# A change to a kernel

A Trainium2 kernel in raw Bass. Each change is traced through the code before it is run; then its result is given, and at the end why.

## The inputs

From the reference program:

~~~python
D_MODEL = 1024
BATCH = 1
SEQ = 512
DEPTH = 2
PLE_DIM = 256
N_EVEN = (DEPTH + 1) // 2
N_ODD = DEPTH // 2
RG_WIDTH = 512
RG_BLOCKS = 8
RG_BLOCK = RG_WIDTH // RG_BLOCKS
RG_CONV = 4
RG_C = 8.0
ML_HEADS = 4
ML_HEAD_DIM = 128
ML_WIDTH = ML_HEADS * ML_HEAD_DIM
ML_CONV = 4
ML_CHUNK = 64
HY_IN = 2 * RG_WIDTH + 4 * ML_WIDTH + 2 * ML_HEADS
HY_MIX = RG_WIDTH + ML_WIDTH
AT_HEADS = 16
AT_KV_HEADS = 4
AT_HEAD_DIM = 64
WINDOW = 128
ROPE_THETA = 10000.0
AT_QKV = (AT_HEADS + 2 * AT_KV_HEADS) * AT_HEAD_DIM
FF_DIM = 3 * D_MODEL
FF_CONV = 3
EPS = 1e-6
N_MIXERS = 4
MACARON_W = 0.5
D_FF = 2816
ROPE_BASE = 10000.0
REL_BUCKETS = 32
REL_MAX_DIST = 128
MLA_HEADS = 16
MLA_Q_RANK = 384
MLA_KV_RANK = 256
MLA_NOPE = 64
MLA_ROPE = 32
MLA_V = 64
MLA_Q_BLOCK = 128
RWKV_HEAD = 64
RWKV_HEADS = D_MODEL // RWKV_HEAD
RWKV_DECAY_LORA = 64
RWKV_A_LORA = 64
RWKV_GATE_LORA = 160
RWKV_GN_EPS = 64e-5
MOBA_HEADS = 16
MOBA_HEAD_DIM = D_MODEL // MOBA_HEADS
MOBA_BLOCK = 256
def setup_inputs(seed=0):
    out = dict(first_inputs(seed))
    for name, value in second_inputs(seed + 1).items():
        if name != "x":
            out[name + "_2"] = value
    return out
def setup_inputs(seed=0):
    import zlib
    import numpy as np
    out = dict(_drawn_inputs(seed))
    spreads = {}
    factors = {'norm_ple': 4.528,
     'rg_b_a': 8.0,
     'rg_b_x': 8.0,
     'ml_conv_b': 6.232,
     'at_q_norm': 8.0,
     'at_k_norm': 8.0,
     'at_sinks': 4.555,
     'ff_conv_b': 3.777,
     'mla_q_norm_2': 8.0,
     'mla_kv_norm_2': 4.984,
     'rwkv_wd1_2': 5.166,
     'rwkv_wd2_2': 4.75,
     'rwkv_a0_2': 4.839,
     'rwkv_gn_w_2': 12.382,
     'rwkv_gn_b_2': 29.003,
     'rwkv_k_k_2': 2.773,
     'rwkv_r_k_2': 3.326}
    for name, (base, spread) in spreads.items():
        noise = np.random.default_rng([zlib.crc32(name.encode()), seed]).standard_normal(out[name].shape)
        drawn = base * np.exp(spread * noise) if base else spread * noise
        out[name] = jnp.asarray(drawn.astype(out[name].dtype))
    for name, factor in factors.items():
        out[name] = (out[name] * factor).astype(out[name].dtype)
    return out
~~~

## The kernel

This version passes the check below. Parts that the changes do not touch are left out, as marked.

~~~python
from contextlib import ExitStack
import numpy as np
import concourse.bass as bass
from concourse import mybir
F32 = mybir.dt.float32
I32 = mybir.dt.int32
ALU = mybir.AluOpType
ACT = mybir.ActivationFunctionType
AX = mybir.AxisListType.X
P = 128
T = 512
NB = T // P
# ... lines 13 to 15 left out
GROUPS = 24
# ... lines 17 to 75 left out
FFN_BLOCKS = GROUPS * 24
TILES = -(-(AT["end"][2] + 2 * FFN_BLOCKS) // TILE)
QUARTERED = {1: FF1, 4: FF1, 6: FF2, 8: FF2, 9: FF2, 11: FF2}
CONVOLVED = (1, 4)
DOWNS = {1: FF1, 4: FF1, 6: FF2, 8: FF2, 9: FF2, 11: FF2}
PARTS = ("P1", "P2", "P6", "P5", "P7", "P4", "P3")
PARTS_TAKEN = ("P6", "P7", "P5", "P4", "P3")
LAST_PARTS = ("P1", "P2", "P6", "P7", "P4", "P5", "P3")
LAST = DB // 2 - 1
HY_PARTS = {"conv": (0, 96), "gates": (160, 8), "v": (168, 32), "o": (128, 32), "g": (96, 32)}
HY_PRODUCTS = {"conv": 0, "gates": 12, "v": 14, "o": 18, "g": 22}
# ... lines 87 to 93 left out
def stream():
    tiles, place, skipped, plain = [], {}, 0, None
    for name, _, _, blocks in STAGES:
        w, n = AT[name][2], int("".join(c for c in name if c.isdigit()) or -1)
        if name == f"up{n}" and n in QUARTERED:
            for p in range(QUARTERED[n]):
                of = []
                for b in range(TILE * p, TILE * p + TILE):
                    at = w + skipped + (48 * (b // 24) + b % 24 if n in CONVOLVED else b)
# ... lines 103 to 108 left out
        elif name == f"down{n}" and n in DOWNS:
            ff = DOWNS[n]
            for q in range(DB // 2):
                for c, (k, nk) in enumerate(chunks(ff)):
                    of = []
                    for e in range(2):
                        at = w + skipped + (2 * q + e) * ff + k
                        if n in CONVOLVED:
# ... lines 117 to 120 left out
            if n in CONVOLVED:
# ... lines 122 to 165 left out
    return sum(what is None for what, _ in STREAM[:n + 1])
def down_parts(n):
    tiles = len(chunks(DOWNS[n]))
    order = []
    for q in range(LAST):
        whole = ("P1", "P2") if q == 0 and n in CONVOLVED else ()
        order += [(tiles * q + c, what) for what in whole for c in range(tiles)]
        order += [(tiles * q + c, what) for c in range(tiles) for what in PARTS if what not in whole]
    if n in CONVOLVED:
        return order + [(tiles * LAST + c, what) for c in range(tiles) for what in LAST_PARTS]
    return order + [(tiles * LAST + c, what) for what in LAST_PARTS for c in range(tiles)]
def up_parts(ff):
    first = [(p, what) for what in ("P1", "P2") for p in range(2)]
    first += [(0, what) for what in ("P3", "P5", "P6", "P7", "P4")] + [(1, what) for what in PARTS[2:]]
    return first + [(p, what) for p in range(2, ff) for what in PARTS]
def sum_buffers():
    place, before, last, turn = {}, {}, {}, 0
    for name, p in QUARTER_NAMES:
        n = int("".join(c for c in name if c.isdigit()))
        if name.startswith("down") and n not in CONVOLVED and p == len(chunks(DOWNS[n])) * (LAST + 1) - 1:
# ... lines 186 to 198 left out
def normed_count(n, k, half):
    return DB + 2 * DB * (n - 1) + DB * half + norm_order(n, half).index(k) + 1
def of_norm(n):
    return 1 + 2 * (n - 1) if n else 0
def part_order():
    part, taken, copied = {}, {}, {}
    for n, ff in QUARTERED.items():
        up, down = f"up{n}", f"down{n}"
        if n in CONVOLVED:
# ... lines 208 to 228 left out
        for t, what in down_parts(n):
# ... lines 230 to 236 left out
def ada_block(g):
    n, first = divmod(g, GROUPS)
# ... lines 239 to 293 left out
def build(nc, io):
    with ExitStack() as ctx:
        def sb(name, *shape):
            return ctx.enter_context(nc.sbuf_tensor(name, [P, *shape], F32))
        names = {}
        def S(name):
            if name not in names:
                names[name] = ctx.enter_context(nc.semaphore(name))
            return names[name]
# ... lines 303 to 322 left out
        bank = [ctx.enter_context(nc.psum_tensor(f"bank{b}", [P, T], F32)) for b in range(8)]
# ... lines 324 to 330 left out
        def pbank(m):
            return bank[m % 4]
        def sbank(s):
            return bank[4 + s % 4]
# ... lines 335 to 345 left out
        UPDATE = {1: "hy_out", 2: "down1", 3: "ple2", 4: "at_out", 5: "down4", 6: "ple5", 7: "down6",
                  8: "mla_out", 9: "down8", 10: "down9", 11: "rw_out", 12: "down11"}
        def update(n, k):
            return AT[UPDATE[n]][0] + k + (2 if k >= 6 else 0)
        def ple_gate(n, j):
            return AT[f"ple{n}"][0] + (j if j < AHEAD else 2 * j - AHEAD)
        def ple_half(n, at):
            return ple_gate(n, 6) + 2 * at
        norm_bank = bank[7]
        def half_bank(n, half):
            return bank[7 if half == 0 else 6 if n in (3, 7, 10) else 2]
        ROOT, RSTD = SM[:, 88:92], SM[:, 92:96]
        part_full, part_taken, part_copied = S("part_full"), S("part_taken"), S("part_copied")
        weight_sums = S("weight_sums")
        def part_is_full(eng, name, p, what):
            eng.wait_ge(part_full, PART[name, p, what] + 1)
        def part_is_taken(eng, name, p, what):
            eng.wait_ge(part_taken, TAKEN[name, p, what] + 1)
        def part_is_copied(eng, name, p, what):
            eng.wait_ge(part_copied, COPIED[name, p, what] + 1)
        def tile_landed(eng, n):
            eng.wait_ge(landed[n % RING], 16 * landings(n))
        def tile_weights(n):
            return ring[:, n % RING, :].rearrange("p (b c) -> p b c", c=P)
        def sums_of(name, p):
            x = (D[:, 5:9, :], B[:, 20:24, :], D[:, 0:4, :])[SUM_BUFFER[name, p]]
            return x.rearrange("p s (i c) -> p s i c", c=P)
        HALF = T // 2
        b_halves = B.rearrange("p a (e t) -> p (a e) t", t=HALF)
        tm_halves = TM.rearrange("p a (e t) -> p (a e) t", t=HALF)
        d_halves = D.rearrange("p a (e t) -> p (a e) t", t=HALF)
        h_halves = H.rearrange("p a (e t) -> p (a e) t", t=HALF)
        half0, half1 = slice(0, HALF), slice(HALF, T)
        def up_sums(which):
            return b_halves[:, 28 + 4 * which:32 + 4 * which, :]
        def down_sums(ff, which):
            return b_halves[:, which * (ff // 2):(which + 1) * (ff // 2), :]
        def conv_down_sum(which, i):
            if which == 0:
                return h_halves[:, i, :]
            if which == 1:
                return b_halves[:, 28 + i, :]
            return h_halves[:, 12 + i, :] if i < 4 else d_halves[:, i - 4, :]
        def z_of(p):
            return D[:, p % 2, :]
        GATE, UPPER = D[:, 2, :], D[:, 3, :]
        def upper_of(p):
            return D[:, 3 + p % 2, :]
        def copy_of(what, p):
            return tm_halves[:, 2 * ("p1", "u2", "u3", "u4").index(what) + p % 2, :]
        def part_bank(what, beside=False):
            return bank[PARTS.index(what)][:, half1 if beside else half0]
        def x_updated(eng, n, k):
            name = UPDATE[n]
            if name.startswith("down") and int(name[4:]) in DOWNS:
                later = k // 2 == LAST
                part_is_taken(eng, name, k // 2, ("P5" if later else "P4") if k % 2 else "P3")
            elif name.startswith("ple"):
                eng.wait_ge(S("ple_added"), (DB + 2) * (n // 6) + k + 1 + (2 if k >= 6 else 0))
            else:
                done(eng, update(n, k))
        def quartered_before(n):
            return n > 0 and UPDATE[n].startswith("down")
        def x_order(n):
            return [k ^ 1 if quartered_before(n) else k for k in range(DB)]
        def last_halves(n):
            return [(6, 0), (7, 0), (7, 1), (6, 1)] if quartered_before(n) else [(6, 0), (7, 0), (6, 1), (7, 1)]
        def half_updated(eng, n, at):
            name = UPDATE[n]
            if quartered_before(n):
                part_is_taken(eng, name, LAST, ("P2", "P4", "P5", "P3")[at])
            elif name.startswith("ple"):
                eng.wait_ge(S("ple_added"), (DB + 2) * (n // 6) + 6 + at + 1)
            else:
                done(eng, AT[name][0] + 6 + at)
        def square_count(n, i):
            return (DB + 6 * (n - 1) if n else 0) + i + 1
        ada_landed = [S(f"ada_landed{j}") for j in range(2)]
        def ada_weights(g):
            return B[:, 6 * (g % 2):6 * (g % 2) + 6, :].rearrange("p a (b c) -> p (a b) c", c=P)
        def ada_sum(g):
            return (D[:, 9, :] if g % 3 == 2 else B[:, 12 + g % 3, :])[:, 0:3 * P]
        def ada_columns(g):
            return bank[7][:, 16:19]
        def ada_halves(p):
            return range(32 * p // 22, 32 * (p + 1) // 22) if p < 22 else range(0)
        def groups_done(p):
            return [h // 2 for h in ada_halves(p) if h % 2]
        def groups_after(p):
            return groups_done(p - 1) if p else []
        def hy_in(what, j=0):
            return AT["hy_in"][0] + HY_PRODUCTS[what] + j
        HY_SMALL = {}
        for what, heads in (("rg", range(8)), ("columns", (0,)), ("rows", range(8)), ("scores", (0, 1)), ("sums", (0,)),
                            ("scores", (2,)), ("sums", (1,)), ("square", (0,)), ("scores", (3,)), ("sums", (2,)),
                            ("square", (1,)), ("sums", (3,)), ("square", (2, 3))):
            for hd in heads:
                for part in range({"scores": NB, "sums": 2}.get(what, 1)):
                    HY_SMALL[what, hd, part] = len(HY_SMALL)
        def hy_small(what, hd=0, part=0):
            return AT["hy_in"][1] + HY_SMALL[what, hd, part]
        AT_ORDER = {}
        LAG = 3
        for w in range(16 + LAG + 1):
            for what, q in (("turned", w - LAG), ("output", w - LAG - 1)):
                if 0 <= q < 16:
                    for half in range(2):
                        AT_ORDER[what, 2 * q + half] = len(AT_ORDER)
        def at_probs(v):
            return (TM if v % 8 < 4 else D)[:, v % 4, :]
        def at_columns(what, w):
            o = 16 * ("max", "sum", "sink", "one").index(what) + 4 * (w % 4)
            return SM[:, o:o + 4]
        def at_scores(v):
            return AT["at"][0] + v
        def at_small(what, v):
            return AT["at"][1] + AT_ORDER[what, v]
        def gn_small(what, j):
            return AT["rw_g"][1] + {"sum": 0, "spread": 1}[what] + j
        def gn_gate(j):
            return AT["rw_g"][0] + j
        def at_in_small(what, b):
            s = AT["at_in"][1]
            return s + ((2 * b - 1 if b else 0) if what == "sum" else 2 * b + 2 - (b == 11))
        MLAG = 3
        def mla_scores(u):
            return bank[4 + u % 4]
        def mla_turned(u):
            return bank[u % 2]
        def mla_output(w):
            return bank[2 + w % 2][:, 0:P]
        def mla_probs(v):
            return (TM if v % 8 < 4 else D)[:, v % 4, 0:(v // 2 % NB + 1) * P]
        def mla_columns(what, w):
            o = 8 * ("max", "sum", "one").index(what) + 2 * (w % 4)
            return SM[:, o:o + 2]
        STEPS = [(c, g) for c in range(NB) for g in range(4)]
        HEAD = 64
        low_scratch = nc.dram_tensor("low_scratch", (P, 64 * P), F32).ap()
        inverse_scratch = nc.dram_tensor("inverse_scratch", (2, 2, P, 1024), F32).ap()
        def rw_in(what, j=0):
            return AT["rw_in"][0] + RW_PRODUCTS[what] + (2 * j if what in ("w2", "a2") else j)
        def rw_in_small(what, j):
            return AT["rw_in"][1] + {"spread": 0, "low": 8, "bonus": 40}[what] + j
        def mixed_with(what, k):
            place = ("k", "w1", "a1", "g", "v", "r").index(what)
            return 3 * DB + 2 * k + place - 1 if what in ("a1", "g") else DB * (place + 1) + k + 1
        def first_mixed(k, half):
            return DB * half + k + 1
        KEY_SUMS, KEY_NORM = bank[4][:, 0:64], D[:, 9, 416:480]
        def chunk(c):
            return slice(c * P, (c + 1) * P)
        def by_head(x):
            return x.rearrange("p (e t) -> p e t", t=P)
        def staging(n):
            return D[:, 3 + n % 2, :]
        small_blocks = [D[:, 5:7, :].rearrange("p a t -> p (a t)"), D[:, 0:2, :].rearrange("p a t -> p (a t)")]
        inverses = [D[:, 7:9, :].rearrange("p a t -> p (a t)"), SQ.rearrange("p a t -> p (a t)")]
        rank_one = D[:, 9, 0:256]
        columns_of = D[:, 9, 256:512]
        MIDDLE, MINUS_MIDDLE, BEFORE, FROM_START, ENDS = \
            (columns_of[:, 32 * n:32 * n + 32].rearrange("p (j c) -> p j c", c=NB) for n in range(5))
        CARRY = SM[:, 0:32].rearrange("p (j c) -> p j c", c=NB)
        D32 = [TM[:, 0, :], TM[:, 2, :]]
        D32T = [TM[:, 1, :], TM[:, 3, :]]
        LOW_T = [D[:, 3, :], D[:, 4, :]]
        LOW32 = D[:, 2, :]
# ... lines 513 to 612 left out
        def _(po):
# ... lines 614 to 625 left out
            def weight_sums_of(n):
                for name, t in QUARTER_NAMES:
# ... lines 628 to 636 left out
                    if SUMS_BEFORE.get((name, t)):
                        other, p = SUMS_BEFORE[name, t]
                        part_is_full(po, other, p, "P7" if other.startswith("up") and p == 0 else "P3")
# ... lines 640 to 647 left out
            po.wait_ge(S("ada_summed"), GROUPS)
# ... lines 649 to 725 left out
        def _(pe):
# ... lines 727 to 771 left out
            def ple_ahead(n, j):
                pe.wait_ge(S(f"p{n // 3}_landed"), 16)
                part_is_taken(pe, f"down{n - 1}", DB // 2 - 1, ("P7", "P4", "P3")[j])
                at["w"] = AT[f"ple{n}"][2] + 10 * j + 8
                for k in range(2):
                    mm(bank[4 + j][:, :], weight(), PT[:, k, :], k == 0, k == 1, S("ple_projected") if k else None)
# ... lines 778 to 791 left out
            def half_sum(n, half):
                if half == 0:
# ... lines 794 to 797 left out
                    slot = x_order(n).index(last_halves(n)[1][0]) % 2
# ... lines 799 to 808 left out
                    else:
                        pe.wait_ge(S("half_squares"), 4 * (n - 1) + 2 * half + x)
                    for e in range(2):
                        t = 2 * half + e
                        source = RB[:, t * P:(t + 1) * P] if x == 0 else SQ[:, x - 1, t * P:(t + 1) * P]
                        last = x == 2 and e == 1
                        mm(out, source, const("pick", t, NB)[:, 2 * half:2 * half + 2], x == 0 and e == 0, last,
                           S("norm_summed") if last else None)
            def half_spread(n, half):
                pe.wait_ge(S("rstd_ready"), of_norm(n) + half + 1)
                assert half
                for t in (2, 3):
                    mm(half_bank(n, half)[:, t * P:(t + 1) * P], RSTD[:, t:t + 1].to_broadcast([P, P]), const("ident"),
                       True, True, S("rstd_spread") if t % 2 else None)
            def project(rhs, kb, ready, cols=P, rows=P):
                m = product()
                for k in range(kb):
                    ready(k)
                    mm(pbank(m)[0:cols, :], weight()[0:rows, 0:cols], rhs(k)[0:rows, :], k == 0, k == kb - 1,
                       product_full if k == kb - 1 else None)
                return m
            def project_by_input(rhs, ready, outputs=4):
                w0, ms = at["w"], [product() for j in range(outputs)]
                if not PLACE[w0][1]:
                    leave_all()
                for k in range(DB):
                    ready(k)
                    for j in range(outputs):
                        mm(pbank(ms[j])[:, :], kept(w0 + DB * j + k), rhs(k), k == 0, k == DB - 1,
                           product_full if k == DB - 1 else None)
                at["w"] = w0 + DB * outputs
                leave_for(at["w"])
            def project_out(n, rhs):
                w0 = at["w"]
                if not PLACE[w0][1]:
                    leave_all()
                for j, half in last_halves(n):
                    m, cols = product(), (half0, half1)[half]
                    if half:
                        leave_for(w0 + DB * (j - 6))
                    for k in range(DB):
                        if half and j == 6 and k == 4:
                            half_sum(n, 0)
                        mm(pbank(m)[:, cols], kept(w0 + DB * (j - 6) + k), rhs(k)[:, cols], k == 0, k == DB - 1,
                           product_full if k == DB - 1 else None)
                at["w"] = w0 + 2 * DB
            def project_in(n, rhs, first, stride=DB):
                w0, ms = at["w"], [product(), product()]
                if not PLACE[w0][1]:
                    leave_all()
                for half, cols in enumerate((half0, half1)):
                    for j in range(2):
                        for k in range(DB):
                            if half == 0:
                                first(j, k)
                            pe.wait_ge(S("normed_ready"), normed_count(n, k, half)) if j == 0 else None
                            mm(pbank(ms[j])[:, cols], kept(w0 + stride * j + k), rhs(k)[:, cols], k == 0, k == DB - 1,
                               product_full if half and k == DB - 1 else None)
                at["w"] = w0 + stride + DB
            def beside_first(n):
                def between(j, k):
                    if (j, k) == (0, 6):
                        half_sum(n, 1)
                    if (j, k) == (1, 2):
                        half_spread(n, 1)
                return between
            def normed():
                return lambda k: pe.wait_ge(S("normed_ready"), k + 1)
            def settled(k):
                pass
            def token_major(rhs_of, kb, cols, ready):
                ms = []
                for k in range(kb):
                    ready(k)
                    w = weight(cols // P)
                    for t in range(NB):
                        if k == 0:
                            ms.append(product())
                        mm(pbank(ms[t])[:, 0:cols], rhs_of(k)[:, t * P:(t + 1) * P], w, k == 0, k == kb - 1,
                           product_full if k == kb - 1 else None)
                return ms
            def ada_group(g):
                pe.wait_ge(S("ada_summed"), g + 1)
                if g:
                    pe.wait_ge(S("ada_taken"), g)
                for j in range(3):
                    mm(ada_columns(g)[:, j:j + 1], ada_sum(g)[:, j * P:(j + 1) * P], const("ones")[:, 0:1], True, True,
                       S("ada_full") if j == 2 else S("ada_column"))
            def part(out, left, right, ni, begins, ends, ready=None):
                for i in range(ni):
                    if ready is not None:
                        ready(i)
                    mm(out, left(i), right(i), begins and i == 0, ends and i == ni - 1, part_full if i == ni - 1 else None)
            def quarter(what, name, p, ni, i0, source, sums, begins, ends, ready=None, beside=False):
                w, s = tile_weights(TILE_OF[name, p]), sums_of(name, p)
                left = {"P1": lambda i: w[:, 2 * i, :], "P2": lambda i: w[:, 2 * i + 1, :],
                        "P4": lambda i: w[:, 9 + 2 * i, :], "P5": lambda i: s[:, 0, i, :],
                        "P6": lambda i: s[:, 1, i, :], "P7": lambda i: s[:, 2, i, :], "P3": lambda i: s[:, 3, i, :]}
                right = {"P1": lambda i: source[:, 2 * (i0 + i), half0], "P2": lambda i: source[:, 2 * (i0 + i) + 1, half0],
                         "P3": lambda i: source[:, 2 * (i0 + i) + 1, half1],
                         "P7": lambda i: source[:, 2 * (i0 + i), half1],
                         "P5": lambda i: sums(0, i0 + i), "P6": lambda i: sums(1, i0 + i),
                         "P4": lambda i: sums(2, i0 + i)}
                part(part_bank(what, beside), left[what], right[what], ni, begins, ends, ready)
            def part_is_free(what, name, p):
                if what == "P1":
                    part_is_copied(pe, name, p, "p1")
                else:
                    part_is_taken(pe, name, p, what)
            def up(n):
                begin(f"up{n}")
                name, ff, at_t = f"up{n}", QUARTERED[n], 4 * list(QUARTERED).index(n)
                leave_all()
                landed_tiles = set()
                for p, what in up_parts(ff):
                    if p not in landed_tiles:
                        landed_tiles.add(p)
                        tile_landed(pe, TILE_OF[name, p])
                    ready = None
                    if p == 0 and what in ("P1", "P2", "P3"):
                        ready = lambda i: pe.wait_ge(S("normed_ready"),
                                                     normed_count(n, 2 * i + (what != "P1"), int(what == "P3")))
                    if what == "P3" if p == 0 else what == "P6":
                        pe.wait_ge(weight_sums, QUARTER_TILES[name, p] + 1)
                    if p == 0 and what in ("P5", "P6", "P7", "P4"):
                        pe.wait_ge(S("token_sums"), at_t + {"P5": 1, "P6": 2, "P7": 3, "P4": 4}[what])
                    if p >= 2 or p == 1 and what not in ("P1", "P2"):
                        part_is_free(what, name, p - 1)
                    elif p == 0 and quartered_before(n):
                        part_is_free(what, UPDATE[n], LAST)
                    elif p == 0 and PARTS.index(what) < 4:
                        b = PARTS.index(what)
                        pe.wait_ge(product_done[b], (at["m"] - b + 3) // 4)
                    quarter(what, name, p, 4, 0, H, lambda j, i: up_sums(j)[:, i, :], True, True, ready,
                            p == 1 and what in ("P1", "P2"))
                    if (p, what) == (0, "P1"):
                        half_sum(n, 1)
                    if (p, what) == (1, "P1"):
                        half_spread(n, 1)
                    if n in CONVOLVED and what == (PARTS[-1] if p else "P4"):
                        for g in groups_after(p):
                            ada_group(GROUPS * CONVOLVED.index(n) + g)
                at["w"] += 2 * ff * DB
            def down(n):
                begin(f"down{n}")
                name, ff = f"down{n}", DOWNS[n]
                parts = chunks(ff)
                conv = n in CONVOLVED
                at_h = 0 if conv else (FF2 // 2 + 1) * (list(DOWNS).index(n) - len(CONVOLVED))
                at_s = 4 * CONVOLVED.index(n) if conv else 0
                begun = set()
                for t, what in down_parts(n):
                    q, c = divmod(t, len(parts))
                    k, nk = parts[c]
                    if t not in begun:
                        begun.add(t)
                        tile_landed(pe, TILE_OF[name, t])
                        if conv and c == 2 and q:
                            for e in range(2):
                                ada_group(GROUPS * CONVOLVED.index(n) + 16 + 2 * q + e)
                    if conv and t == 2 and what == "P6":
                        for e in range(2):
                            ada_group(GROUPS * CONVOLVED.index(n) + 16 + e)
                    ready = None
                    if q == 0 and conv and what in ("P1", "P2"):
                        ready = lambda i: part_is_taken(pe, f"up{n}", k + 2 * i + (what == "P2"), "MUL")
                    if q == 0 and not conv and what == "P1":
                        ready = lambda i: pe.wait_ge(S("hidden_ready"), at_h + k // 2 + i + 1)
                    if what == "P6":
                        pe.wait_ge(weight_sums, QUARTER_TILES[name, t] + 1)
                    if q == 0 and not conv and what == "P4":
                        pe.wait_ge(S("hidden_ready"), at_h + ff // 2 + 1)
                    if t == 0 and conv and what in ("P6", "P7", "P4"):
                        pe.wait_ge(S("conv_hidden_sums"), at_s + {"P6": 2, "P7": 3, "P4": 4}[what])
                    if c == 0:
                        part_is_free(what, *((name, q - 1) if q else (f"up{n}", ff - 1)))
                    sums = conv_down_sum if conv else lambda j, i: down_sums(ff, j)[:, i, :]
                    quarter(what, name, t, nk // 2, k // 2, A, sums, c == 0, c == len(parts) - 1, ready)
                    if q == LAST and what == "P5" and c == (len(parts) - 1 if conv else 0):
                        half_sum(n + 1, 0)
                at["w"] += DB * ff
            def ple(n):
                begin(f"norm{n}")
                ple_ahead(n, 0)
                ple_ahead(n, 1)
                half_sum(n, 1)
                ple_ahead(n, 2)
                at["w"] = AT[f"ple{n}"][2]
                begin(f"ple{n}")
                w0 = at["w"]
                project_in(n, lambda k: H[:, k, :], lambda j, k: half_spread(n, 1) if (j, k) == (1, 0) else None, 10)
                for j in range(2, 6):
                    at["w"] = w0 + 10 * j
                    if j == 2:
                        leave_for(at["w"])
                    project(lambda k: H[:, k, :], DB, settled)
                    if j >= AHEAD:
                        project(lambda k: PT[:, k, :], 2, settled)
                for j, half in last_halves(n + 1):
                    cols = (half0, half1)[half]
                    if half:
                        leave_for(w0 + 10 * j)
                    for rhs, kb, first in ((H, DB, 0), (PT, 2, DB)):
                        m = product()
                        for k in range(kb):
                            if rhs is H and half and j == 6 and k == 6:
                                half_sum(n + 1, 0)
                            mm(pbank(m)[:, cols], kept(w0 + 10 * j + first + k), rhs[:, k, cols], k == 0, k == kb - 1,
                               product_full if k == kb - 1 else None)
                at["w"] = w0 + 10 * DB
            pe.wait_ge(S("x_landed0"), 16)
            for _ in range(5):
                pe.matmul(bank[0][:, :], X[:, 0, 0:P], X[:, 0, :], start=True, stop=True)
            pe.wait_ge(S("first_constants_landed"), 16)
            norm_sum()
            begin("hy_in")
            h = lambda k: H[:, k, :]
            w0 = AT["hy_in"][2]
            def filler(what, j):
                at["w"] = w0 + HY_PARTS[what][0] + DB * j
                project(h, DB, settled)
            for j in range(12):
                project(h, DB, normed() if j == 0 else settled)
                if j == 5:
                    pe.wait_ge(S("constants_landed"), 16)
                    pe.wait_ge(S("rg_blocks_landed"), 16)
                    for r in range(4):
                        pe.wait_ge(S("conv_done"), r + 1)
                        for g in range(2):
                            s = small()
                            mm(sbank(s)[:, :], B[:, g, r * P:(r + 1) * P], B[:, 4 + r, :], True, True, small_full)
            at["w"] = w0 + HY_PARTS["gates"][0]
            mi, mf = product(), product()
            for k in range(DB):
                w = weight()
                mm(pbank(mi)[0:4, :], w[:, 0:4], h(k), k == 0, k == DB - 1, product_full if k == DB - 1 else None)
                mm(pbank(mf)[0:4, :], w[:, 4:8], h(k), k == 0, k == DB - 1, product_full if k == DB - 1 else None)
            def gate_columns():
                pe.wait_ge(S("gate_rows"), 2)
                s = small()
                for t in range(NB):
                    i = pe.transpose(sbank(s)[:, 4 * t:4 * t + 4], A[0:4, 20, t * P:(t + 1) * P], const("ident")[0:4, 0:4])
                i.then_inc(small_full, 1)
            def gate_row(row):
                for hd in range(4):
                    s = small()
# ... lines 1055 to 1551 left out
        def _(act):
# ... lines 1553 to 1574 left out
            def half_square(n, which):
                k, half = last_halves(n)[which]
                cols, slot = (half0, half1)[half], x_order(n).index(k) % 2
# ... lines 1578 to 1630 left out
            def up_gelu(n, layer):
# ... lines 1632 to 1637 left out
                for p in range(FF1):
                    part_is_full(act, name, max(p, 1), "P1")
                    if p >= 2:
                        part_is_taken(act, name, p - 2, "P6")
                    a(copy_of("p1", p), part_bank("P1", p == 1), ACT.Identity).then_inc(part_copied, 1)
                    if p == 0:
                        ada_load(GROUPS * layer)
                        ada_load(GROUPS * layer + 1)
# ... lines 1646 to 1648 left out
                    for g in groups_done(p):
                        ada_load(GROUPS * layer + g + 2)
                    a(GATE, z_of(p), ACT.Identity, scale=w(p), bias=b(p)).then_inc(S("tap_ready"), 1)
                gelu(FF1 - 1)
                add_copies(n, lambda q: [ada_load(GROUPS * layer + 18 + 2 * q + e) for e in range(2) if q < 3])
            def add_copies(n, between=None):
                name, tiles = f"down{n}", len(chunks(DOWNS[n]))
                for q in range(DB // 2):
                    if between is not None:
                        between(q)
                    part_is_full(act, name, tiles * q + tiles - 1, "P1")
                    if q >= 2:
                        part_is_taken(act, name, q - 2, "P6")
                    a(copy_of("p1", q), part_bank("P1"), ACT.Identity).then_inc(part_copied, 1)
# ... lines 1663 to 1840 left out
            def up_silu(n):
                name, ff = f"up{n}", QUARTERED[n]
                for p in range(ff):
                    part_is_full(act, name, max(p, 1), "P1")
                    if p >= 2:
                        part_is_taken(act, name, p - 2, "P6")
                    a(copy_of("p1", p), part_bank("P1", p == 1), ACT.Identity).then_inc(part_copied, 1)
# ... lines 1848 to 2026 left out
        def _(dve):
# ... lines 2028 to 2080 left out
            def add_half_square(n):
                slot = x_order(n).index(last_halves(n)[0][0]) % 2
# ... lines 2083 to 2085 left out
            def columns(g):
                dve.wait_ge(S("ada_full"), g + 1)
                tt(mods3[:, g, :], ada_columns(g), bias3[:, g, :], ALU.add).then_inc(S("ada_taken"), 1)
# ... lines 2089 to 2100 left out
            def ada_half(layer, h):
                g = GROUPS * layer + h // 2
# ... lines 2103 to 2113 left out
            def up_gelu(n, layer):
# ... lines 2115 to 2125 left out
                for p in range(FF1):
# ... lines 2127 to 2131 left out
                    if p:
                        for g in groups_after(p - 1):
                            columns(GROUPS * layer + g)
                        taps(p - 1)
                    part_is_full(dve, name, p, "P6")
                    tt(u2, p1, part_bank("P6"), ALU.add).then_inc(part_taken, 1)
                    part_is_taken(dve, name, p, "P6")
# ... lines 2139 to 2142 left out
                    part_is_full(dve, name, p, "P7")
                    tt(u3, u2, part_bank("P7"), ALU.add).then_inc(part_taken, 1)
                    part_is_taken(dve, name, p, "P7")
# ... lines 2146 to 2166 left out
                for g in groups_after(FF1 - 1):
                    columns(GROUPS * layer + g)
# ... lines 2169 to 2179 left out
            def add_last(name, n, t, sub, between, rooted, begun):
# ... lines 2181 to 2190 left out
                part_is_full(dve, name, t, "P6")
                tt(u2, p1, part_bank("P6"), ALU.add).then_inc(part_taken, 1)
                add_half_square(n)
                part_is_taken(dve, name, LAST, "P6")
                part_is_full(dve, name, t, "P7")
                tt(u3, u2, part_bank("P7"), ALU.add).then_inc(part_taken, 1)
                part_is_taken(dve, name, LAST, "P7")
# ... lines 2198 to 2209 left out
            def add_quarters(name, q, t, sub, between):
# ... lines 2211 to 2220 left out
                part_is_full(dve, name, t, "P6")
                tt(u2, p1, part_bank("P6"), ALU.add).then_inc(part_taken, 1)
                part_is_taken(dve, name, q, "P6")
# ... lines 2224 to 2226 left out
                part_is_full(dve, name, t, "P7")
                tt(u3, u2, part_bank("P7"), ALU.add).then_inc(part_taken, 1)
                part_is_taken(dve, name, q, "P7")
# ... lines 2230 to 2257 left out
            def add_conv(n, layer):
                for q in range(DB // 2):
                    for h in range(32 + 4 * q, 36 + 4 * q):
                        ada_half(layer, h)
                    for e in range(2):
                        columns(GROUPS * layer + 16 + 2 * q + e)
# ... lines 2264 to 2268 left out
            def ple(n, between={}):
                for j in range(6):
# ... lines 2271 to 2274 left out
                    if j < AHEAD:
                        dve.wait_ge(S("ple_projected"), AHEAD * (n // 3) + j + 1)
                        own(tt(TM[:, 2 + j % 2, :], TM[:, j % 2, :], bank[4 + j][:, :], ALU.mult))
# ... lines 2278 to 2323 left out
            def conv(j):
# ... lines 2325 to 2333 left out
            for j in range(6):
                conv(j)
# ... lines 2336 to 2338 left out
            conv(6)
# ... lines 2340 to 2342 left out
            for j in range(4):
                own(dve.reciprocal(B[:, 8 + j, :], B[:, 8 + j, :]))
                conv(7 + j)
            own(tt(B[:, 16:20, :], B[:, 16:20, :], B[:, 8:12, :], ALU.mult))
            ts(B[:, 16:20, :], B[:, 16:20, :], 1e-33, None, ALU.max).then_inc(S("rg_ratio"), 1)
            conv(11)
# ... lines 2349 to 2527 left out
            def up_silu(n):
# ... lines 2529 to 2537 left out
                for p in range(ff):
# ... lines 2539 to 2544 left out
                    part_is_full(dve, name, p, "P6")
                    tt(u2, p1, part_bank("P6"), ALU.add).then_inc(part_taken, 1)
                    part_is_taken(dve, name, p, "P6")
                    part_is_full(dve, name, p, "P5")
                    tt(u4, u2, part_bank("P5"), ALU.add)
                    part_is_full(dve, name, p, "P7")
                    tt(u3, u2, part_bank("P7"), ALU.add).then_inc(part_taken, 1)
                    part_is_taken(dve, name, p, "P7")
# ... lines 2553 to 2965 left out
~~~

## The check

Each version is built for the chip and then run in the instruction-level simulator with its race detector on. The run must end, and the outputs must be finite and agree with the reference within bounds. A version can fail by a data race, a semaphore race, a deadlock, NaN or inf, wrong values, a read of memory that it has not written, or a refusal by the build. The simulator fills memory that was never written with NaN and refuses most reads of bytes that still belong to an earlier tile.

## Change 1, to the kernel above

~~~diff
--- before.py
+++ after.py
@@ -426,7 +426,7 @@
         def ada_sum(g):
             return (D[:, 9, :] if g % 3 == 2 else B[:, 12 + g % 3, :])[:, 0:3 * P]
         def ada_columns(g):
-            return bank[7][:, 16:19]
+            return bank[7][:, 16 + 4 * (g % 2):19 + 4 * (g % 2)]
         def ada_halves(p):
             return range(32 * p // 22, 32 * (p + 1) // 22) if p < 22 else range(0)
         def groups_done(p):
@@ -889,8 +889,8 @@
                 return ms
             def ada_group(g):
                 pe.wait_ge(S("ada_summed"), g + 1)
-                if g:
-                    pe.wait_ge(S("ada_taken"), g)
+                if g >= 2:
+                    pe.wait_ge(S("ada_taken"), g - 1)
                 for j in range(3):
                     mm(ada_columns(g)[:, j:j + 1], ada_sum(g)[:, j * P:(j + 1) * P], const("ones")[:, 0:1], True, True,
                        S("ada_full") if j == 2 else S("ada_column"))
~~~

### Trace

**Step 1, the diff.**
- Hunk 1, `ada_columns(g)`: PSUM `bank[7]` columns 16:19 for even g become 16:19, and for odd g 20:23. PE writes through it and DVE reads through it. The bank stays 7.
- Hunk 2, `ada_group(g)`: the PE wait on `ada_taken` falls from g (for g ≥ 1) to g − 1 (for g ≥ 2).

**Step 2, addresses.** With g = 0 the slice is 16:19. With g = 1 it is 20:23, g = 2 gives 16:19, and g = 47 gives 20:23. Width is three each time, matching the loop `for j in range(3)`. All lie within the 512 columns of one bank. The reader `tt(mods3[:, g, :], ada_columns(g), bias3[:, g, :], ALU.add)` takes the same function of g. Callers on both sides pass the global number: PE passes `GROUPS * CONVOLVED.index(n) + ...` and DVE passes `GROUPS * layer + ...`. Parity therefore agrees, also from 23 to 24. Shapes and names stay legal.

**Step 3, reuse of the same bytes.** Does group g overwrite group g − 2 before it is read? `ada_taken` is incremented once per `columns(g)`, in rising g. For g = 2 the wait is 1, so columns(0) has completed. For g = 17 it is 16, so columns(15) has. For g = 47 it is 46, so columns(45) has. Bytewise, the two slots are protected. For g = 0 and 1 no earlier group used the slot. The increments come from DVE alone in the printed code, so a lower threshold adds no ambiguity.

**Step 4, accumulate bits.** Every matmul in the group passes `True, True`. The Trainium skill's PSUM page says that such a start clears bits across the bank but leaves data. The neighbouring three columns of the previous group keep their finished values, and nothing accumulates onto them. No wrong value follows from this.

**Step 5, the sources.** `ada_sum(g)` rotates over three buffers. Matmuls of group g still wait for `ada_summed >= g + 1`. `columns(g)` still waits for `ada_full >= g + 1`, so DVE learns of PE's reads as before. The guards inside `ada_half` are left out, but the diff moves no writer there. PE running earlier only reads sooner after its own data wait.

**Step 6, back-to-back groups in `down`.** At t = 2, `what == "P6"`, q = 0, n = 1, PE runs `for e in range(2): ada_group(... 16 + e)`.
- Group 16 waits for `ada_summed >= 17` and `ada_taken >= 15`, writes bank 7 columns 16:19 on 128 partitions, and raises `ada_full` to 17.
- Group 17 waits for `ada_summed >= 18` and `ada_taken >= 16`. The second is met by columns(15). It writes bank 7 columns 20:23.

On DVE, `add_conv` does `ada_half` for h = 32 to 35, which covers groups 16 and 17, and only then calls `columns(16)` and `columns(17)`. Is columns(16) ordered before the matmuls of group 17? columns(16) starts once `ada_full` is 17, and it alone brings `ada_taken` to 17. PE no longer asks for 17 before group 17. Both group sums precede columns(16) in DVE's program, so `ada_summed` does not order it either. DVE's read of bank 7 and PE's write of bank 7 are released by the same moment with nothing between them.

**Step 7, do different columns help?** The PSUM page says that TensorE writing and VectorE reading one bank and 32-partition quadrant at once collide even at disjoint columns, and that guards must go by bank and quadrant. Both accesses span all four quadrants. The kernel's own guard respects this elsewhere: `part_is_full(act, name, max(p, 1), "P1")` makes ACT wait for the p = 1 product in half1 before it reads half0 of the same bank. The suspicion is therefore a finding: an unordered PE write and DVE read on bank 7.

**Step 8, other trips.** The pairs q = 1 (groups 18 and 19), q = 2 (groups 20 and 21) and q = 3 (groups 22 and 23) issue the same way, at c = 2. Group 23 waits for 22, met by columns(21), while columns(22) may be reading. In `up` at most one group falls on each p: group 0 after p = 2, and group 1 after p = 3. PE's P3 at p = 3 waits for the P3 of p = 2 to be taken, which comes before `columns(0)` in DVE's next trip. The `ada_half` lines that might add order are left out. The exposure could begin there, but the `down` pairs do not depend on it.

**Step 9, weighing.** No cycle arises, because a wait was only loosened. Bytes and values remain right if bank conflicts are ignored. The forecast is a report of a PSUM bank conflict on bank 7 between PE's next group and DVE's `columns`. The remaining doubt is whether the detector counts disjoint columns of one bank.

Verdict before the run: it fails with a data race (chance of passing: 17 in 100).

### Result

The version failed with a data race.

~~~text
PsumBankConflict: PSUM bank conflict (core 0): PE WRITE(bank7) and the earlier DVE READ(bank7) both use PSUM bank 7, partitions 0-31, and nothing orders them: the earlier instruction is DVE instruction #245 and engine PE is only synchronized with DVE instructions through #243.
Prior Instruction I-20000 : DVE TensorTensor wait:S[ada_full]>=1 out=[dt.float32@modulations_set:[[144, 128], [1, 3]]] in=[dt.float32@bank7_set+16:[[512, 128], [1, 3]], dt.float32@vector_columns_set+408:[[680, 128], [1, 3]]] op=AluOpType.add  update:S[ada_taken]++1
Current Instruction I-4142 :  PE Matmult wait:S[ada_summed]>=2 out=[dt.float32@bank7_set+20:[[512, 128], [1, 1]]] in=[dt.float32@constant_matrices_set+144:[[2384, 128], [1, 1]], dt.float32@area_b_set+6656:[[12288, 128], [1, 128]]] start_tensor_calc=True stop_tensor_calc=True tile_size=(128, 128) tile_position=(0, 0)  update:S[ada_column]++1
~~~

## Why change 1 failed

Another version passed the same check. Against the failing version:

~~~diff
--- before.py
+++ after.py
@@ -426,7 +426,7 @@
         def ada_sum(g):
             return (D[:, 9, :] if g % 3 == 2 else B[:, 12 + g % 3, :])[:, 0:3 * P]
         def ada_columns(g):
-            return bank[7][:, 16 + 4 * (g % 2):19 + 4 * (g % 2)]
+            return bank[7][:, 16:19]
         def ada_halves(p):
             return range(32 * p // 22, 32 * (p + 1) // 22) if p < 22 else range(0)
         def groups_done(p):
@@ -889,8 +889,8 @@
                 return ms
             def ada_group(g):
                 pe.wait_ge(S("ada_summed"), g + 1)
-                if g >= 2:
-                    pe.wait_ge(S("ada_taken"), g - 1)
+                if g:
+                    pe.wait_ge(S("ada_taken"), g)
                 for j in range(3):
                     mm(ada_columns(g)[:, j:j + 1], ada_sum(g)[:, j * P:(j + 1) * P], const("ones")[:, 0:1], True, True,
                        S("ada_full") if j == 2 else S("ada_column"))
@@ -963,12 +963,8 @@
                     if t not in begun:
                         begun.add(t)
                         tile_landed(pe, TILE_OF[name, t])
-                        if conv and c == 2 and q:
-                            for e in range(2):
-                                ada_group(GROUPS * CONVOLVED.index(n) + 16 + 2 * q + e)
-                    if conv and t == 2 and what == "P6":
-                        for e in range(2):
-                            ada_group(GROUPS * CONVOLVED.index(n) + 16 + e)
+                    if conv and c == 2 and what in (("P1", "P6") if q else ("P6", "P7")):
+                        ada_group(GROUPS * CONVOLVED.index(n) + 16 + 2 * q + int(what == ("P6" if q else "P7")))
                     ready = None
                     if q == 0 and conv and what in ("P1", "P2"):
                         ready = lambda i: part_is_taken(pe, f"up{n}", k + 2 * i + (what == "P2"), "MUL")
~~~

The message names group 1's matmul (`wait:S[ada_summed]>=2`, so g = 1, writing `bank7_set+20`) and DVE's `columns(0)` (`wait:S[ada_full]>=1`, reading `bank7_set+16`). After the change, `if g >= 2` gives group 1 no `ada_taken` wait.

In `up`, `groups_after(2)` is [0] and `groups_after(3)` is [1], so PE issues group 1 after P3 of p = 3. That P3 waits only for P3 of p = 2 to be taken. DVE runs `columns(0)` at the head of its trip p = 3, after that point. This matches the report that PE is synchronized through #243 while the reader is #245. `ada_summed` gives no order after `columns(0)` either, as the message shows.

The deciding rule is in the PSUM page and the message: accesses by two engines to one bank and quadrant must be ordered, disjoint columns included. Moving odd groups to columns 20:23 separates bytes, not banks.

The restored `if g:` with `pe.wait_ge(S("ada_taken"), g)` cures it: each group waits for the preceding group's read. Restoring 16:19 alone would leave the race. The third hunk of the diff only moves where `down` issues groups 16 to 23 of each layer and does not touch this pair. In the kernel before the change, which also passes and lacks that hunk, the same wait protected the pair. A chip can be harmed: the page reports `PSUM_COLLISION`, wrong reads and status 1004 where the accesses overlap.

The trace in hindsight. The forecast was right. Steps 6 and 7 decided it: the loosened wait and the bank-and-quadrant rule. The message's pair is groups 0 and 1 in `up`, which step 8 placed correctly (after p = 2 and p = 3) but left as "could begin there" because `ada_half` is left out; the result settles that no order came from it. The claim in step 6 that `ada_summed` does not order the pair also leaned on those lines. The `down` pairs, such as 16 and 17, are likely races too, not run; the restored wait orders them in the passing version. Step 9's doubt about disjoint columns is settled for the checker by the message.

To carry over. When a wait is loosened because a PSUM buffer was doubled, check whether both slots lie in one bank and quadrant; if so, the write and the other engine's read there must still be ordered (the writer waits for the read, or the reader for the write), even at disjoint columns.
